# The separator between register-valued waits and the Pool queue's row gathers in the expert loops, with a slightly larger scratch tensor

A Trainium2 kernel in raw Bass, reviewed for correctness before it was run.

## The reference

~~~python
import jax, jax.numpy as jnp
from jax import lax
import numpy as np
D_MODEL = 1024
BATCH = 1
SEQ = 512
DEPTH = 1
HEAD_DIM = D_MODEL // 16
N_FOX_HEADS = 4
N_DIL_HEADS = 4
N_CONV_GROUPS = 4
N_POOL_GROUPS = 4
D_FOX = N_FOX_HEADS * HEAD_DIM
D_DIL = N_DIL_HEADS * HEAD_DIM
D_CONV = N_CONV_GROUPS * HEAD_DIM
D_POOL = N_POOL_GROUPS * HEAD_DIM
D_MIX = D_FOX + D_DIL + D_CONV + D_POOL
POOL_GROUP = D_POOL // N_POOL_GROUPS
IN_SIZES = (D_FOX, D_FOX, D_FOX, D_DIL, D_DIL, D_DIL, D_CONV, D_CONV, D_CONV, D_POOL, N_FOX_HEADS)
D_IN = sum(IN_SIZES)
Q_BLOCK = 128
DILATION_PATTERNS = ((128, 1), (512, 4), (2048, 16))
CONV_WIDTH = 3
POOL_WINDOWS = (2, 4, 8, 16)
N_EXPERTS = 16
N_EXPERT_GROUPS = 4
EXPERTS_PER_GROUP = N_EXPERTS // N_EXPERT_GROUPS
TOP_K = 2
D_EXPERT = D_MODEL // 2
ALPHA = (2 * DEPTH) ** 0.25
BETA = (8 * DEPTH) ** -0.25
LN_EPS = 1e-5
kernel_name = 'hybrid_fox_dilated_conv_pool_grouped_moe'
def layer_norm(x, g, b):
    xf = x.astype(jnp.float32)
    mu = jnp.mean(xf, axis=-1, keepdims=True)
    var = jnp.mean(jnp.square(xf - mu), axis=-1, keepdims=True)
    y = (xf - mu) * lax.rsqrt(var + LN_EPS) * g.astype(jnp.float32) + b.astype(jnp.float32)
    return y.astype(x.dtype)
def to_heads(t, n_heads):
    b, s, _ = t.shape
    return t.reshape(b, s, n_heads, HEAD_DIM).transpose(0, 2, 1, 3)
def from_heads(t):
    b, h, s, d = t.shape
    return t.transpose(0, 2, 1, 3).reshape(b, s, h * d)
def forgetting_attention(q, k, v, log_f):
    B, H, S, D = q.shape
    nb = S // Q_BLOCK
    c = jnp.cumsum(log_f, axis=-1)
    qb = q.reshape(B, H, nb, Q_BLOCK, D).transpose(2, 0, 1, 3, 4)
    cqb = c.reshape(B, H, nb, Q_BLOCK).transpose(2, 0, 1, 3)
    kpos = jnp.arange(S)
    scale = D ** -0.5
    def block(args):
        qi, ci, bi = args
        s = jnp.einsum('bhqd,bhkd->bhqk', qi, k).astype(jnp.float32) * scale
        s = s + (ci[..., :, None] - c[..., None, :])
        qpos = bi * Q_BLOCK + jnp.arange(Q_BLOCK)
        s = jnp.where(kpos[None, :] <= qpos[:, None], s, -jnp.inf)
        p = jax.nn.softmax(s, axis=-1)
        return jnp.einsum('bhqk,bhkd->bhqd', p.astype(v.dtype), v)
    out = lax.map(block, (qb, cqb, jnp.arange(nb)))
    return out.transpose(1, 2, 0, 3, 4).reshape(B, H, S, D)
def banded_window_attention(q, k, v, window):
    B, G, L, D = q.shape
    nb = -(-L // Q_BLOCK)
    Lp = nb * Q_BLOCK
    pad_end = ((0, 0), (0, 0), (0, Lp - L), (0, 0))
    pad_front = ((0, 0), (0, 0), (Q_BLOCK, 0), (0, 0))
    q = jnp.pad(q, pad_end)
    kp = jnp.pad(jnp.pad(k, pad_end), pad_front)
    vp = jnp.pad(jnp.pad(v, pad_end), pad_front)
    def banded(t):
        prev = t[:, :, :Lp].reshape(B, G, nb, Q_BLOCK, D)
        cur = t[:, :, Q_BLOCK:].reshape(B, G, nb, Q_BLOCK, D)
        return jnp.concatenate([prev, cur], axis=3)
    kb, vb = banded(kp), banded(vp)
    qb = q.reshape(B, G, nb, Q_BLOCK, D)
    s = jnp.einsum('bgnqd,bgnkd->bgnqk', qb, kb).astype(jnp.float32) * (D ** -0.5)
    qpos = jnp.arange(nb)[:, None] * Q_BLOCK + jnp.arange(Q_BLOCK)[None, :]
    kpos = jnp.arange(nb)[:, None] * Q_BLOCK - Q_BLOCK + jnp.arange(2 * Q_BLOCK)[None, :]
    dist = qpos[:, :, None] - kpos[:, None, :]
    valid = (dist >= 0) & (dist <= window) & (kpos[:, None, :] >= 0)
    s = jnp.where(valid, s, -jnp.inf)
    lse = jax.nn.logsumexp(s, axis=-1, keepdims=True)
    p = jnp.exp(s - lse)
    o = jnp.einsum('bgnqk,bgnkd->bgnqd', p.astype(v.dtype), vb)
    return o.reshape(B, G, Lp, D)[:, :, :L], lse[..., 0].reshape(B, G, Lp)[:, :, :L]
def dilated_attention(q, k, v):
    B, H, S, D = q.shape
    outs, lses = [], []
    for w, r in DILATION_PATTERNS:
        L = S // r
        def split(t):
            return t.reshape(B, H, L, r, D).transpose(0, 1, 3, 2, 4).reshape(B, H * r, L, D)
        o, lse = banded_window_attention(split(q), split(k), split(v), w // r)
        outs.append(o.reshape(B, H, r, L, D).transpose(0, 1, 3, 2, 4).reshape(B, H, S, D))
        lses.append(lse.reshape(B, H, r, L).transpose(0, 1, 3, 2).reshape(B, H, S))
    wts = jax.nn.softmax(jnp.stack(lses), axis=0)
    return jnp.einsum('pbhs,pbhsd->bhsd', wts.astype(q.dtype), jnp.stack(outs))
def short_conv_mixer(b_gate, c_gate, h, conv_w):
    u = c_gate * h
    y = lax.conv_general_dilated(u, conv_w[:, None, :], window_strides=(1,),
                                 padding=((CONV_WIDTH - 1, 0),),
                                 dimension_numbers=('NWC', 'WIO', 'NWC'),
                                 feature_group_count=u.shape[-1])
    return b_gate * y
def multiscale_pool_mixer(u, pool_w, pool_scale):
    B, S, C = u.shape
    uf = u.astype(jnp.float32)
    cs0 = jnp.pad(jnp.cumsum(uf, axis=1), ((0, 0), (1, 0), (0, 0)))
    t = jnp.arange(S)
    groups = []
    for gi, w in enumerate(POOL_WINDOWS):
        sl = slice(gi * POOL_GROUP, (gi + 1) * POOL_GROUP)
        c = cs0[:, :, sl]
        lagged = jnp.pad(c, ((0, 0), (w - 1, 0), (0, 0)))[:, :S]
        count = jnp.minimum(t + 1, w).astype(jnp.float32)[None, :, None]
        groups.append((c[:, 1:] - lagged) / count - uf[:, :, sl])
    p = jnp.stack(groups, axis=2).astype(u.dtype)
    y = jnp.einsum('bsgc,gcd->bsgd', p, pool_w).reshape(B, S, C)
    return y * pool_scale
def route(x2, w_router, router_bias):
    T = x2.shape[0]
    s = jax.nn.sigmoid((x2 @ w_router).astype(jnp.float32))
    sel = s + router_bias.astype(jnp.float32)
    grp = sel.reshape(T, N_EXPERT_GROUPS, EXPERTS_PER_GROUP)
    grp_score = jnp.sum(lax.top_k(grp, TOP_K)[0], axis=-1)
    best = jnp.argmax(grp_score, axis=-1)
    in_group = (jnp.arange(N_EXPERTS) // EXPERTS_PER_GROUP)[None, :] == best[:, None]
    _, idx = lax.top_k(jnp.where(in_group, sel, -jnp.inf), TOP_K)
    gate = jnp.take_along_axis(s, idx, axis=-1)
    gate = gate / jnp.sum(gate, axis=-1, keepdims=True)
    return jnp.sum(jax.nn.one_hot(idx, N_EXPERTS, dtype=jnp.float32) * gate[..., None], axis=1)
def moe_ffn(x, comb, w_gate, w_up, w_down):
    B, S, D = x.shape
    x2 = x.reshape(-1, D)
    out = jnp.zeros(x2.shape, jnp.float32)
    for e in range(N_EXPERTS):
        h = jax.nn.silu(x2 @ w_gate[e]) * (x2 @ w_up[e])
        out = out + comb[:, e:e + 1] * (h @ w_down[e]).astype(jnp.float32)
    return out.astype(x.dtype).reshape(B, S, D)
def setup_inputs(seed: int = 0) -> dict:
    key = jax.random.key(seed)
    ks = jax.random.split(key, 17)
    f32 = jnp.float32
    nrm = lambda k, shape: jax.random.normal(k, shape, f32)
    return {
        'x': nrm(ks[0], (BATCH, SEQ, D_MODEL)),
        'w_in': nrm(ks[1], (DEPTH, D_MODEL, D_IN)) * D_MODEL ** -0.5,
        'b_f': 2.0 + 0.1 * nrm(ks[2], (DEPTH, N_FOX_HEADS)),
        'conv_w': nrm(ks[3], (DEPTH, CONV_WIDTH, D_CONV)) * CONV_WIDTH ** -0.5,
        'pool_w': nrm(ks[4], (DEPTH, N_POOL_GROUPS, POOL_GROUP, POOL_GROUP)) * POOL_GROUP ** -0.5,
        'pool_scale': 1.0 + 0.02 * nrm(ks[5], (DEPTH, D_POOL)),
        'w_o': nrm(ks[6], (DEPTH, D_MIX, D_MODEL)) * (D_MIX ** -0.5 * BETA),
        'ln1_g': 1.0 + 0.02 * nrm(ks[7], (DEPTH, D_MODEL)),
        'ln1_b': 0.02 * nrm(ks[8], (DEPTH, D_MODEL)),
        'w_router': nrm(ks[9], (D_MODEL, N_EXPERTS)) * D_MODEL ** -0.5,
        'router_bias': 0.01 * nrm(ks[10], (N_EXPERTS,)),
        'w_gate': nrm(ks[11], (DEPTH, N_EXPERTS, D_MODEL, D_EXPERT)) * D_MODEL ** -0.5,
        'w_up': nrm(ks[12], (DEPTH, N_EXPERTS, D_MODEL, D_EXPERT)) * D_MODEL ** -0.5,
        'w_down': nrm(ks[13], (DEPTH, N_EXPERTS, D_EXPERT, D_MODEL)) * (D_EXPERT ** -0.5 * BETA),
        'ln2_g': 1.0 + 0.02 * nrm(ks[14], (DEPTH, D_MODEL)),
        'ln2_b': 0.02 * nrm(ks[15], (DEPTH, D_MODEL)),
    }
def reference(x, w_in, b_f, conv_w, pool_w, pool_scale, w_o, ln1_g, ln1_b,
              w_router, router_bias, w_gate, w_up, w_down, ln2_g, ln2_b):
    B, S, D = x.shape
    offsets = [int(o) for o in np.cumsum(IN_SIZES)[:-1]]
    for l in range(DEPTH):
        proj = x @ w_in[l]
        fq, fk, fv, dq, dk, dv, cb, cc, ch, pu, fl = jnp.split(proj, offsets, axis=-1)
        log_f = jax.nn.log_sigmoid((fl + b_f[l]).astype(jnp.float32)).transpose(0, 2, 1)
        ya = from_heads(forgetting_attention(to_heads(fq, N_FOX_HEADS), to_heads(fk, N_FOX_HEADS),
                                             to_heads(fv, N_FOX_HEADS), log_f))
        yb = from_heads(dilated_attention(to_heads(dq, N_DIL_HEADS), to_heads(dk, N_DIL_HEADS),
                                          to_heads(dv, N_DIL_HEADS)))
        yc = short_conv_mixer(cb, cc, ch, conv_w[l])
        yd = multiscale_pool_mixer(pu, pool_w[l], pool_scale[l])
        mix = jnp.concatenate([ya, yb, yc, yd], axis=-1) @ w_o[l]
        x = layer_norm(ALPHA * x + mix, ln1_g[l], ln1_b[l])
        comb = route(x.reshape(-1, D), w_router, router_bias)
        x = layer_norm(ALPHA * x + moe_ffn(x, comb, w_gate[l], w_up[l], w_down[l]), ln2_g[l], ln2_b[l])
    return x
_drawn_inputs = setup_inputs
def setup_inputs(seed=0):
    import zlib
    import numpy as np
    out = dict(_drawn_inputs(seed))
    spreads = {}
    factors = {'b_f': 26.32, 'pool_scale': 4.196, 'ln2_g': 8.275, 'ln2_b': 8.237}
    for name, (base, spread) in spreads.items():
        noise = np.random.default_rng([zlib.crc32(name.encode()), seed]).standard_normal(out[name].shape)
        drawn = base * np.exp(spread * noise) if base else spread * noise
        out[name] = __import__('jax').numpy.asarray(drawn.astype(out[name].dtype))
    for name, factor in factors.items():
        out[name] = (out[name] * factor).astype(out[name].dtype)
    return out
~~~

## The kernel before

This version passed the check below.

Parts that the change does not touch are left out, as marked.

~~~python
from contextlib import ExitStack
import numpy as np
import concourse.bass as bass
from concourse import mybir
F32 = mybir.dt.float32
BF16 = mybir.dt.bfloat16
I32 = mybir.dt.int32
U32 = mybir.dt.uint32
ALU = mybir.AluOpType
ACT = mybir.ActivationFunctionType
AX = mybir.AxisListType
P = 128
S = 512
D = 1024
NT = S // P
NC = D // P
HD = D // 16
GW = 4 * HD
NH = 8
E = 16
EG = 4
F = D // 2
NF = F // P
CAP = 96
CHUNKS = -(-S // CAP)
EROWS = CHUNKS * CAP
PATTERNS = ((128, 1), (512, 4), (2048, 16))
WINDOWS = (2, 4, 8, 16)
ALPHA = 2.0 ** 0.25
EPS = 1e-5
NEG = -1e30
SPLIT = 640
OFF = [P * (i * (i + 1) // 2) for i in range(NT)]
PROBS = P * (NT * (NT + 1) // 2)
BLOCKS = ["fq", "fk", "fv", "dq", "dk", "dv", "pu", "cc", "ch", "cb"]
BLOCK_COL = dict(fq=0, fk=1, fv=2, dq=3, dk=4, dv=5, cb=6, cc=7, ch=8, pu=9)
NSLOT = 6
UNITS0 = [("fq", 0), ("fq", 1), ("fk", 0), ("fk", 1), ("fv", 0), ("fv", 1)]
FILL = [[("dq", 0), ("dq", 1)], [("dk", 0), ("dk", 1)], [("dv", 0), ("dv", 1)], [("pu", 0), ("pu", 1)],
        [("cc", 0), ("ch", 0)], [("cb", 0), ("cc", 1)], [("ch", 1), ("cb", 1)], []]
UNITS = UNITS0 + [u for f in FILL for u in f] + [("pool", 0), ("pool", 1)]
NX = 2 * NT
ON_DVE = ("fv", "dv", "ch", "cb")
def unit_engine(n):
    if n < NX:
        return "dve" if n % 2 else "act"
    return "dve" if UNITS[n - NX][0] in ON_DVE else "act"
def unit_count(n):
    return sum(unit_engine(m) == unit_engine(n) for m in range(n + 1))
def unit_no(u):
    return NX + UNITS.index(u)
C_IDENT = 0
C_TRI = C_IDENT + P
C_DIL = C_TRI + P
C_UP = C_DIL + S
C_POOL = C_UP + S
C_LOW = C_POOL + 34
C_ROW = C_LOW + 16
C_TOK = C_ROW + E
NCONST = C_TOK + 1 + NT
def constants():
    c = np.zeros((P, NCONST), np.float32)
    q, k = np.arange(P)[:, None], np.arange(P)[None, :]
    c[:, C_IDENT:C_IDENT + P] = q == k
    c[:, C_TRI:C_TRI + P] = np.where(k <= q, 0.0, NEG)
    for b in range(NT):
        dist = q + P * (NT - 1 - b) - k
        n = sum(((dist >= 0) & (dist % r == 0) & (dist // r <= w // r)).astype(np.int64) for w, r in PATTERNS)
        c[:, C_DIL + P * b:C_DIL + P * (b + 1)] = np.where(n > 0, np.log(np.maximum(n, 1)), NEG)
    c[:, C_UP:C_UP + S] = np.arange(S)[None, :] >= q
    for t in range(2):
        for half in range(2):
            w = WINDOWS[2 * t + half]
            rows = slice(64 * half, 64 * half + 64)
            c[rows, C_POOL + 16 * t:C_POOL + 16 * t + 16] = 1.0 / np.minimum(np.arange(16) + 1, w)
            c[rows, C_POOL + 32 + t] = 1.0 / w
    c[:, C_LOW:C_LOW + 16] = (np.arange(4)[None, :] < np.arange(4)[:, None]).reshape(1, 16)
    c[:, C_ROW:C_ROW + E] = EROWS * np.arange(E)
    c[:, C_TOK] = np.arange(P)
    c[:, C_TOK + 1:C_TOK + 1 + NT] = P * np.arange(NT)
    selectors = np.repeat(np.eye(4, dtype=np.float32), P, axis=1)
    return c, selectors, np.broadcast_to(np.arange(EROWS, dtype=np.float32), (P, EROWS)).copy()
def build(nc, x, w_in, b_f, conv_w, pool_w, pool_scale, w_o, ln1_g, ln1_b, w_router, router_bias,
          w_gate, w_up, w_down, ln2_g, ln2_b, consts, selectors, slot_numbers, out):
    x1_rows = nc.dram_tensor("x1_rows", [S, D], F32, kind="Internal").ap()
    y_rows = nc.dram_tensor("y_rows", [E * EROWS, D], F32, kind="Internal").ap()
    x_v = x.rearrange("a (t p) d -> (a t) p d", p=P)
    out_v = out.rearrange("a (t p) d -> (a t) p d", p=P)
    w_in_v = w_in.rearrange("l (c p) n -> p (l c) n", p=P)
    w_o_v = w_o.rearrange("l (c p) n -> p (l c) n", p=P)
    w_gate_v = w_gate.rearrange("l e (p c) n -> (l e) p (c n)", c=NC)
    w_up_v = w_up.rearrange("l e (p c) n -> (l e) p (c n)", c=NC)
    w_down_v = w_down.rearrange("l e (c p) n -> (l e) p c n", p=P)
    w_router_v = w_router.rearrange("(p c) n -> p c n", c=NC)
    x1_rows_v = x1_rows.rearrange("(t p) d -> t p d", p=P)
    with ExitStack() as ctx:
        def sb(name, shape, dt=F32):
            return ctx.enter_context(nc.sbuf_tensor(name, shape, dt))
        def sem(name):
            return ctx.enter_context(nc.semaphore(name))
        WREG = NC * F
        wbuf = sb("wbuf", [P, 6 * WREG])
        x_sb = sb("x_sb", [P, NT, D])
        ln_gb = sb("ln_gb", [P, 2, D])
        heads_region = sb("heads_region", [P, NH * S])
        v_region = sb("v_region", [P, 2 * NT * GW])
        probs_region = sb("probs_region", [P, 4 * PROBS])
        cbc_region = sb("cbc_region", [P, 2 * S])
        mix_region = sb("mix_region", [P, NC * S])
        local_region = sb("local_region", [P, 2082])
        osb_region = sb("osb_region", [P, 2 * NT * P])
        cst = sb("cst", [P, NCONST])
        small = sb("small", [P, 1424])
        gate_w = [wbuf[:, 3 * b * WREG:(3 * b + 1) * WREG].rearrange("p (c n) -> p c n", c=NC) for b in range(2)]
        up_w = [wbuf[:, (3 * b + 1) * WREG:(3 * b + 2) * WREG].rearrange("p (c n) -> p c n", c=NC) for b in range(2)]
        down_w = [wbuf[:, (3 * b + 2) * WREG:(3 * b + 3) * WREG].rearrange("p (c n) -> p c n", c=NF)
                  for b in range(2)]
        in_w = [wbuf[:, s * NC * GW:(s + 1) * NC * GW].rearrange("p (c n) -> p c n", c=NC) for s in range(NSLOT)]
        o_w = wbuf[:, 3 * WREG:5 * WREG].rearrange("p (c n) -> p c n", c=NC)
        xT = wbuf[:, 5 * WREG:6 * WREG].rearrange("p (c s) -> p c s", c=NC)
        qkT = heads_region[:, :].rearrange("p (m s) -> p m s", m=NH)
        v_sb = v_region[:, :].rearrange("p (g t n) -> p g t n", g=2, t=NT)
        probs = [probs_region[:, b * PROBS:(b + 1) * PROBS] for b in range(2)]
        probsT = [probs_region[:, (2 + b) * PROBS:(3 + b) * PROBS] for b in range(2)]
        cbc = [cbc_region[:, b * S:(b + 1) * S] for b in range(2)]
        mixT = mix_region[:, :].rearrange("p (c s) -> p c s", c=NC)
        osb = [osb_region[:, b * NT * P:(b + 1) * NT * P].rearrange("p (t n) -> p t n", t=NT) for b in range(2)]
        conv_c = local_region[:, 0:512]
        conv_u = local_region[:, 512:512 + 514]
        pool_u = [local_region[:, 1026 + 528 * c:1554 + 528 * c] for c in range(2)]
        pool_a, pool_b = ln_gb[:, 0, 0:528], ln_gb[:, 1, 0:528]
        cT = mix_region[0:4, 2 * S:3 * S]
        select_head = mix_region[0:4, 3 * S:4 * S]
        x1p = heads_region[:, :].rearrange("p (t c q) -> p t c q", t=NT, c=NC)
        x1T = probs_region[:, 0:NC * S].rearrange("p (c s) -> p c s", c=NC)
        xg = [v_region[:, b * D:(b + 1) * D] for b in range(2)]
        xgT = local_region[:, 0:NC * CAP].rearrange("p (c s) -> p c s", c=NC)
        act_g = local_region[:, 768:768 + NF * CAP]
        hT = local_region[:, 1152:1152 + NF * CAP]
        y_sb = [mix_region[:, b * D:(b + 1) * D] for b in range(2)]
        onehot = [osb_region[:, b * 192:(b + 1) * 192].bitcast(BF16).rearrange("p (t s) -> p t s", t=NT)
                  for b in range(2)]
        slots = cbc_region[:, 0:EROWS]
        ya = [probs_region[:, (2 * b) * D:(2 * b + 1) * D] for b in range(2)]
        yb = [probs_region[:, (2 * b + 1) * D:(2 * b + 2) * D] for b in range(2)]
        ident = cst[:, C_IDENT:C_IDENT + P]
        tri = cst[:, C_TRI:C_TRI + P]
        dil = cst[:, C_DIL:C_DIL + S]
        upper = cst[:, C_UP:C_UP + S]
        at = [0]
        def piece(n):
            at[0] += n
            return small[:, at[0] - n:at[0]]
        w_f = piece(NC * 4).rearrange("p (c n) -> p c n", c=NC)
        bf_b = piece(4)
        conv_k = piece(6).rearrange("p (c k) -> p c k", c=2)
        pool_s = piece(2)
        pool_wd = piece(2 * P).rearrange("p (c n) -> p c n", c=2)
        router_w = piece(NC * E).rearrange("p (c n) -> p c n", c=NC)
        rbias = piece(E)
        eps = piece(1)
        z_f = piece(16)
        az_f = piece(16)
        ls_f = piece(16)
        c_col = piece(16)
        peak = piece(4 * NH)
        npeak = piece(4 * NH)
        total = piece(4 * NH)
        rtotal = piece(4 * NH)
        stats = piece(12)
        moments = piece(2 * NT)
        lnv = piece(NT)
        r0 = piece(NT)
        nwt = piece(4)
        rstd = piece(NT)
        nmr = piece(NT)
        sg = piece(64)
        sel = piece(64)
        rank = piece(64)
        inpair = piece(64)
        chosen = piece(64)
        first = piece(64)
        tmp64 = piece(64)
        posm = piece(64)
        gscore = piece(16)
        grank = piece(16)
        gates = piece(2 * NT)
        gsum = piece(NT)
        yrow_f = piece(2 * NT)
        yrow = piece(2 * NT).bitcast(U32)
        idx = [piece(1).bitcast(U32) for _ in range(2)]
        most_f = piece(1)
        most = piece(1).bitcast(I32)
        at[0] += at[0] % 2
        chosen_b = piece(32).bitcast(BF16)
        upper_b = piece(64).bitcast(BF16)
        ones_b = piece(64).bitcast(BF16)
        tok_b = piece(4).bitcast(BF16)
        cmp_a = osb_region[:, 512:768]
        cmp_b = osb_region[:, 768:1024]
        bank = [ctx.enter_context(nc.psum_tensor(f"bank{b}", [P, 512], F32)) for b in range(8)]
        unit_bank = bank[0:2]
        score_bank = bank[2:4]
        turn_bank = bank[4:6]
        head_bank = bank[6]
        misc_bank = bank[7]
        logit_bank = bank[6]
        count_bank = bank[7]
        g_bank, u_bank, xg_bank, y_bank, idx_bank = bank[0], bank[1], bank[2:4], bank[4:6], bank[6]
        x_in = [sem(f"x_in{t}") for t in range(NT)]
        ident_in, wf_in, consts_in, select_in = sem("ident_in"), sem("wf_in"), sem("consts_in"), sem("select_in")
        bf_in, chan_in, router_in = sem("bf_in"), sem("chan_in"), sem("router_in")
        poolw_in, ln1_in, ln2_in, slots_in, wo_in = (sem("poolw_in"), sem("ln1_in"), sem("ln2_in"), sem("slots_in"),
                                                     sem("wo_in"))
        block_in = [sem(f"block_in_{b}") for b in BLOCKS]
        gate_in = [sem(f"gate_in{b}") for b in range(2)]
        up_in = [sem(f"up_in{b}") for b in range(2)]
        down_in = [sem(f"down_in{b}") for b in range(2)]
        unit_full, unit_act, unit_dve = sem("unit_full"), sem("unit_act"), sem("unit_dve")
        fl_full, az_ready, sp_ready, ls_ready = sem("fl_full"), sem("az_ready"), sem("sp_ready"), sem("ls_ready")
        cum_full, cum_act = sem("cum_full"), sem("cum_act")
        bias_ready = sem("bias_ready")
        score_full, peak_ready, exp_ready = sem("score_full"), sem("peak_ready"), sem("exp_ready")
        turn_full, turn_dve, turn_act = sem("turn_full"), sem("turn_dve"), sem("turn_act")
        head_full, head_dve = sem("head_full"), sem("head_dve")
        pair_full, pair_act = sem("pair_full"), sem("pair_act")
        pads_ready, pool_ready = sem("pads_ready"), sem("pool_ready")
        wo_full, wo_free = sem("wo_full"), sem("wo_free")
        var_ready, rsq_ready, ln_half, x1_dve, x1_pool, x1p_ready = (
            sem("var_ready"), sem("rsq_ready"), sem("ln_half"), sem("x1_dve"), sem("x1_pool"), sem("x1p_ready"))
        x1_out = sem("x1_out")
        x1t_full, x1t_act, x1t_dve = sem("x1t_full"), sem("x1t_act"), sem("x1t_dve")
        logit_full, esig_ready, chosen_ready, count_full = (sem("logit_full"), sem("esig_ready"),
                                                            sem("chosen_ready"), sem("count_full"))
        tok_ready, yrow_ready, most_ready, ax_ready = (sem("tok_ready"), sem("yrow_ready"), sem("most_ready"),
                                                       sem("ax_ready"))
        onehot_ready, idx_full, idx_ready = sem("onehot_ready"), sem("idx_full"), sem("idx_ready")
        rows_in = [sem(f"rows_in{b}") for b in range(2)]
        xg_full, xg_act, xg_dve = sem("xg_full"), sem("xg_act"), sem("xg_dve")
        g_full, eg_ready, silu_ready, u_full, h_ready = (sem("g_full"), sem("eg_ready"), sem("silu_ready"),
                                                         sem("u_full"), sem("h_ready"))
        y_full, y_act, y_dve = sem("y_full"), sem("y_act"), sem("y_dve")
        y_out = [sem(f"y_out{b}") for b in range(2)]
        m_step = {n: sem(f"more_{n}") for n in ("onehot", "idx_full", "idx", "rows", "xg_full", "xg", "g_full", "eg",
                                                "u_full", "h", "y_full", "y", "out", "gate_in", "up_in", "down_in",
                                                "dve", "onehot_pe")}
        ya_in = [sem(f"ya_in{b}") for b in range(2)]
        yb_in = [sem(f"yb_in{b}") for b in range(2)]
        fin_var, fin_rsq, fin_norm, fin_g, fin_ready = (sem("fin_var"), sem("fin_rsq"), sem("fin_norm"),
                                                        sem("fin_g"), sem("fin_ready"))
        fin_sum = sem("fin_sum")
        out_done = [sem(f"out_done{b}") for b in range(2)]
        dve_step, act_step, pool_step = sem("dve_step"), sem("act_step"), sem("pool_step")
        npeak_ready = sem("npeak_ready")
        def unit_emptied(eng, n):
            eng.wait_ge(unit_act if unit_engine(n) == "act" else unit_dve, unit_count(n))
        def wait_apart(eng, tally, signal, value):
            eng.wait_ge(signal, value)
            eng.reg_add(tally, tally, 1)
        def experts(eng, body):
            with eng.Fori(0, E // 2 - 1) as i:
                for b in range(2):
                    body(i * 2 + b, i, b, True, True)
            body(E - 2, E // 2 - 1, 0, True, False)
            body(E - 1, E // 2 - 1, 1, False, False)
        def more_chunks(eng, body, after=None):
            eng.wait_ge(most_ready, 1)
            peak_rows = eng.value_load(most[0:1, :], min_val=0, max_val=S)
            with eng.If(peak_rows > CAP):
                with eng.Fori(0, E) as e:
                    with eng.Fori(1, CHUNKS) as j:
                        body(e, j, e * (CHUNKS - 1) + (j - 1))
                if after:
                    after()
        block = ctx.enter_context(nc.Block())
        @block.sync
        def _(sp):
            for t in range(NT):
                sp.dma_start(x_sb[:, t, :], x_v[t]).then_inc(x_in[t], 16)
                if t == 0:
                    sp.dma_start(ident, consts[:, C_IDENT:C_IDENT + P]).then_inc(ident_in, 16)
            sp.dma_start(w_f, w_in_v[:, :, 10 * GW:10 * GW + 4]).then_inc(wf_in, 16)
            def load_block(n):
                col = BLOCK_COL[BLOCKS[n]] * GW
                sp.dma_start(in_w[n % NSLOT], w_in_v[:, :, col:col + GW]).then_inc(block_in[n], 16)
            def block_multiplied(n):
                sp.wait_ge(unit_full, unit_no((BLOCKS[n], 1)) + 1)
            load_block(0)
            load_block(1)
            sp.dma_start(bf_b, b_f.broadcast_to([P, 4])).then_inc(bf_in, 16)
            sp.dma_start(select_head, selectors).then_inc(select_in, 16)
            sp.dma_start(cst[:, P:], consts[:, P:]).then_inc(consts_in, 16)
            for n in range(2, NSLOT):
                load_block(n)
            for c in range(2):
                for k in range(3):
                    sp.dma_start(conv_k[:, c, k:k + 1],
                                 conv_w[0, k, c * P:(c + 1) * P].rearrange("(p a) -> p a", a=1)).then_inc(chan_in, 16)
                sp.dma_start(pool_s[:, c:c + 1],
                             pool_scale[0, c * P:(c + 1) * P].rearrange("(p a) -> p a", a=1)).then_inc(chan_in, 16)
            sp.wait_ge(pads_ready, 1)
            for g in range(4):
                r = 64 * (g % 2)
                sp.dma_start(pool_wd[r:r + 64, g // 2, r:r + 64], pool_w[0, g]).then_inc(poolw_in, 16)
            sp.dma_start(router_w, w_router_v).then_inc(router_in, 16)
            sp.dma_start(rbias, router_bias.rearrange("(a n) -> a n", a=1).broadcast_to([P, E]))\
                .then_inc(router_in, 16)
            for n in range(NSLOT, len(BLOCKS)):
                block_multiplied(n - NSLOT)
                load_block(n)
            sp.dma_start(o_w, w_o_v).then_inc(wo_in, 16)
            sp.wait_ge(pool_ready, 2)
            sp.dma_start(ln_gb[:, 0, :], ln1_g.broadcast_to([P, D])).then_inc(ln1_in, 16)
            sp.dma_start(ln_gb[:, 1, :], ln1_b.broadcast_to([P, D])).then_inc(ln1_in, 16)
            block_multiplied(len(BLOCKS) - 1)
            sp.dma_start(gate_w[0].rearrange("p c n -> p (c n)"), w_gate_v[0]).then_inc(gate_in[0], 16)
            sp.dma_start(up_w[0].rearrange("p c n -> p (c n)"), w_up_v[0]).then_inc(up_in[0], 16)
            sp.dma_start(down_w[0], w_down_v[0]).then_inc(down_in[0], 16)
            sp.dma_start(down_w[1], w_down_v[1]).then_inc(down_in[1], 16)
            sp.wait_ge(wo_full, 1)
            sp.dma_start(slots, slot_numbers).then_inc(slots_in, 16)
            for t in range(NT):
                sp.wait_ge(x1p_ready, t + 1)
                sp.dma_start(x1_rows_v[t], x1p[:, t].rearrange("p c q -> p (c q)")).then_inc(x1_out, 16)
            sp.dma_start(gate_w[1].rearrange("p c n -> p (c n)"), w_gate_v[1]).then_inc(gate_in[1], 16)
            sp.dma_start(up_w[1].rearrange("p c n -> p (c n)"), w_up_v[1]).then_inc(up_in[1], 16)
            sp.wait_ge(x1_dve, NT)
            sp.wait_ge(x1_pool, NT)
            sp.dma_start(ln_gb[:, 0, :], ln2_g.broadcast_to([P, D])).then_inc(ln2_in, 16)
            sp.dma_start(ln_gb[:, 1, :], ln2_b.broadcast_to([P, D])).then_inc(ln2_in, 16)
            def expert(e, i, b, ahead1, ahead2):
                if ahead2:
                    sp.wait_ge(g_full, e + 1)
                    sp.dma_start(gate_w[b].rearrange("p c n -> p (c n)"),
# ... lines 335 to 365 left out
        def _(pe):
# ... lines 367 to 589 left out
            pe.wait_ge(rows_in[0], 16)
            turn_rows(xg[0]).then_inc(xg_full, 1)
            def expert(e, i, b, ahead1, ahead2):
                pe.wait_ge(xg_act, e + 1)
# ... lines 594 to 602 left out
                if ahead1:
                    pe.wait_ge(rows_in[1 - b], i * 16 + 16 * (b + 1))
                    turn_rows(xg[1 - b]).then_inc(xg_full, 1)
                pe.wait_ge(down_in[b], i * 16 + 16)
                pe.wait_ge(h_ready, e + 1)
# ... lines 608 to 611 left out
            def more(e, j, n):
                pe.wait_ge(m_step["onehot"], n + 1)
                token_numbers(idx_bank[0:CAP, 0:1], onehot[0]).then_inc(m_step["idx_full"], 1)
                pe.wait_ge(m_step["rows"], 16 * (n + 1))
                turn_rows(xg[0]).then_inc(m_step["xg_full"], 1)
                pe.wait_ge(m_step["xg"], n + 1)
                pe.wait_ge(m_step["gate_in"], 16 * (n + 1))
# ... lines 619 to 629 left out
        def _(dve):
# ... lines 631 to 728 left out
            def rsqrt_refined(t):
# ... lines 730 to 735 left out
                done(nc.vector.tensor_tensor(rstd[:, t:t + 1], nwt[:, 2:3], r, ALU.mult))
            def shift(t, signal):
                nc.vector.scalar_tensor_tensor(out=nmr[:, t:t + 1], in0=moments[:, 2 * t:2 * t + 1], scalar=-1.0,
                                               in1=rstd[:, t:t + 1], op0=ALU.mult, op1=ALU.mult).then_inc(signal, 1)
            def moments_of(src, t, signal):
                for half in range(2):
                    done(nc.vector.bn_stats(stats[:, 6 * half:6 * half + 6], src[:, half * 512:(half + 1) * 512]))
                nc.vector.bn_aggr(moments[:, 2 * t:2 * t + 2], stats).then_inc(signal, 1)
            def first_norm(t):
                dve.wait_ge(wo_full, t + 1)
# ... lines 746 to 813 left out
            def number_rows(e, b):
                dve.wait_ge(idx_full, e + 1)
                nc.vector.tensor_copy(idx[b][0:CAP, :], idx_bank[0:CAP, 0:1]).then_inc(idx_ready, 1)
            dve.wait_ge(slots_in, 16)
            for b in range(2):
# ... lines 819 to 822 left out
            nc.vector.tensor_copy(most[0:1, :], most_f[0:1, :]).then_inc(most_ready, 1)
            dve.wait_ge(xg_full, 1)
            nc.vector.tensor_copy(xgT[:, 4:8, :], xg_bank[1][:, 0:4 * CAP].rearrange("p (c s) -> p c s", c=4))\
                .then_inc(xg_dve, 1)
# ... lines 827 to 848 left out
            PER = 2
# ... lines 850 to 855 left out
            def expert(e, i, b, ahead1, ahead2):
# ... lines 857 to 867 left out
                if ahead1:
                    dve.wait_ge(xg_full, e + 2)
                    nc.vector.tensor_copy(xgT[:, 4:8, :], xg_bank[1][:, 0:4 * CAP]
                                          .rearrange("p (c s) -> p c s", c=4)).then_inc(xg_dve, 1)
# ... lines 872 to 876 left out
            def more(e, j, n):
                mark_slots(e, onehot[0], j * CAP).then_inc(m_step["onehot"], 1)
                dve.wait_ge(m_step["idx_full"], n + 1)
                nc.vector.tensor_copy(idx[0][0:CAP, :], idx_bank[0:CAP, 0:1]).then_inc(m_step["idx"], 1)
                dve.wait_ge(m_step["xg_full"], n + 1)
                for k in range(2):
                    ins = nc.vector.tensor_copy(xgT[:, 4 * k:4 * k + 4, :], xg_bank[k][:, 0:4 * CAP]
# ... lines 884 to 919 left out
        def _(act):
# ... lines 921 to 973 left out
                if k == 3:
                    empty_sums(2)
                if k == 5:
                    empty_sums(3)
            for h in range(NH):
                for i in range(NT):
                    s = NT * h + i
                    n = (i + 1) * P
                    p = probs[h % 2][:, OFF[i]:OFF[i] + n]
                    act.wait_ge(npeak_ready, s + 1)
                    nc.scalar.activation(p, p, ACT.Exp, bias=npeak[:, s:s + 1],
                                         accum_out=total[:, s:s + 1]).then_inc(exp_ready, 1)
                if h <= 1:
                    empty_sums(4 + h)
                for u in FILL[h]:
                    if unit_engine(unit_no(u)) == "act":
                        empty_unit(u)
                act.wait_ge(turn_full, NT * (h + 1))
                if h >= 2:
                    act.wait_ge(head_full, h - 1)
                nc.scalar.copy(probsT[h % 2][:, OFF[3]:OFF[3] + NT * P], turn_bank[1][:, :]).then_inc(turn_act, 1)
                if h and h % 2 == 0:
                    m = h // 2 - 1
                    act.wait_ge(pair_full, m + 1)
                    nc.scalar.copy(mixT[:, m, :], misc_bank[:, :]).then_inc(pair_act, 1)
            empty_unit(("pool", 0))
            empty_unit(("pool", 1))
            act.wait_ge(pair_full, 4)
            nc.scalar.copy(mixT[:, 3, :], misc_bank[:, :]).then_inc(pair_act, 1)
            def rsqrt(t, ready, signal):
                act.wait_ge(ready, t + 1)
                done(nc.scalar.activation(lnv[:, t:t + 1], moments[:, 2 * t + 1:2 * t + 2], ACT.Ln, bias=eps))
                nc.scalar.activation(r0[:, t:t + 1], lnv[:, t:t + 1], ACT.Exp, scale=-0.5).then_inc(signal, 1)
            def empty_x1(t):
                act.wait_ge(x1t_full, t + 1)
                nc.scalar.copy(x1T[:, 0:4, t * P:(t + 1) * P],
                               turn_bank[0][:, :].rearrange("p (c q) -> p c q", c=4)).then_inc(x1t_act, 1)
            for t in range(NT):
                rsqrt(t, var_ready, rsq_ready)
                act.wait_ge(x1_dve, t + 1)
                act.wait_ge(x1_pool, t + 1)
                nc.scalar.copy(x1p[:, t], x_sb[:, t, :].rearrange("p (q c) -> p c q", c=NC)).then_inc(x1p_ready, 1)
                if t:
                    empty_x1(t - 1)
            empty_x1(NT - 1)
            act.wait_ge(logit_full, NT)
            nc.scalar.activation(sg, logit_bank[:, 0:64], ACT.Exp, scale=-1.0).then_inc(esig_ready, 1)
            act.wait_ge(xg_full, 1)
            nc.scalar.copy(xgT[:, 0:4, :], xg_bank[0][:, 0:4 * CAP].rearrange("p (c s) -> p c s", c=4))\
                .then_inc(xg_act, 1)
            def expert(e, i, b, ahead1, ahead2):
                act.wait_ge(g_full, e + 1)
                act.wait_ge(h_ready, e)
                nc.scalar.activation(act_g, g_bank[:, 0:NF * CAP], ACT.Exp, scale=-1.0).then_inc(eg_ready, 1)
                if ahead1:
                    act.wait_ge(xg_full, e + 2)
                    nc.scalar.copy(xgT[:, 0:4, :], xg_bank[0][:, 0:4 * CAP]
                                   .rearrange("p (c s) -> p c s", c=4)).then_inc(xg_act, 1)
                act.wait_ge(y_full, e + 1)
                act.wait_ge(y_out[b], i * 16)
                nc.scalar.copy(y_sb[b][0:CAP, 0:512], y_bank[0][0:CAP, :]).then_inc(y_act, 1)
            experts(act, expert)
            def more(e, j, n):
                act.wait_ge(m_step["g_full"], n + 1)
                nc.scalar.activation(act_g, g_bank[:, 0:NF * CAP], ACT.Exp, scale=-1.0).then_inc(m_step["eg"], 1)
            act.wait_ge(h_ready, E)
            more_chunks(act, more)
            for t in range(NT):
                rsqrt(t, fin_var, fin_rsq)
                act.wait_ge(fin_sum, t + 1)
                nc.scalar.activation(ya[t % 2], ya[t % 2], ACT.Identity, scale=rstd[:, t:t + 1],
                                     bias=nmr[:, t:t + 1]).then_inc(fin_norm, 1)
        @block.gpsimd
        def _(pool):
            steps = [0]
            tally = pool.alloc_register("tally")
            pool.reg_mov(tally, 0)
            def done(ins):
                steps[0] += 1
                ins.then_inc(pool_step, 1)
                pool.wait_ge(pool_step, steps[0])
            done(nc.gpsimd.memset(pool_wd, 0.0))
            done(nc.gpsimd.memset(conv_u[:, 0:2], 0.0))
            for c in range(2):
                done(nc.gpsimd.memset(pool_u[c][:, 0:16], 0.0))
            done(nc.gpsimd.memset(pool_a[:, 0:16], 0.0))
            nc.gpsimd.memset(pool_b[:, 0:16], 0.0).then_inc(pads_ready, 1)
            pool.wait_ge(consts_in, 16)
            for h in range(4):
                pool.wait_ge(cum_act, 3 + h)
                if h >= 2:
                    pool.wait_ge(turn_full, NT * (h - 1))
                for i in range(NT):
                    p = probs[h % 2][:, OFF[i]:OFF[i] + (i + 1) * P]
                    done(nc.gpsimd.tensor_scalar(p, cbc[h % 2][:, 0:(i + 1) * P], c_col[:, 4 * i + h:4 * i + h + 1],
                                                 None, ALU.add))
                    ins = nc.gpsimd.tensor_tensor(p[:, i * P:(i + 1) * P], p[:, i * P:(i + 1) * P], tri, ALU.add)
                    if i < NT - 1:
                        done(ins)
                ins.then_inc(bias_ready, 1)
            def doubled(dst, src, w, rows=slice(0, P)):
                done(nc.gpsimd.tensor_tensor(dst[rows, 16:528], src[rows, 16:528], src[rows, 16 - w:528 - w], ALU.add))
            rc = cst[:, C_POOL:C_POOL + 32].rearrange("p (c k) -> p c k", c=2)
            low, high = slice(0, 64), slice(64, P)
            for c in range(2):
                pool.wait_ge(unit_act, unit_count(unit_no(("pu", c))))
                doubled(pool_a, pool_u[c], 1)
                if c == 0:
                    doubled(pool_b, pool_a, 2, high)
                else:
                    doubled(pool_b, pool_a, 2)
                    doubled(pool_a, pool_b, 4)
                    doubled(pool_b, pool_a, 8, high)
                for rows, sums in ((low, pool_a), (high, pool_b)):
                    done(nc.gpsimd.tensor_tensor(sums[rows, 16:32], sums[rows, 16:32], rc[rows, c, :], ALU.mult))
                    done(nc.gpsimd.tensor_scalar(sums[rows, 32:528], sums[rows, 32:528],
                                                 cst[rows, C_POOL + 32 + c:C_POOL + 33 + c], None, ALU.mult))
                    ins = nc.gpsimd.tensor_tensor(pool_u[c][rows, 16:528], sums[rows, 16:528],
                                                  pool_u[c][rows, 16:528], ALU.subtract)
                    if rows is low:
                        done(ins)
                ins.then_inc(pool_ready, 1)
                pool.wait_ge(pool_ready, c + 1)
            pool.wait_ge(ln1_in, 32)
            for t in range(NT):
                pool.wait_ge(ln_half, 2 * t + 2)
                v = x_sb[:, t, SPLIT:D]
                done(nc.gpsimd.tensor_tensor(v, v, ln_gb[:, 0, SPLIT:D], ALU.mult))
                nc.gpsimd.tensor_tensor(v, v, ln_gb[:, 1, SPLIT:D], ALU.add).then_inc(x1_pool, 1)
            def gather(dst, rows, numbers, signal):
                nc.gpsimd.indirect_dma_start(dst, None, rows, bass.IndirectOffsetOnAxis(ap=numbers, axis=0))\
                    .then_inc(signal, 16)
            pool.wait_ge(x1_out, 16 * NT)
            for b in range(2):
                pool.wait_ge(idx_ready, b + 1)
                gather(xg[b][0:CAP, :], x1_rows, idx[b][0:CAP, :], rows_in[b])
            def expert(e, i, b, ahead1, ahead2):
                if ahead2:
                    pool.wait_ge(idx_ready, e + 3)
                    wait_apart(pool, tally, xg_full, e + 1)
                    gather(xg[b][0:CAP, :], x1_rows, idx[b][0:CAP, :], rows_in[b])
            experts(pool, expert)
            def more(e, j, n):
                wait_apart(pool, tally, m_step["idx"], n + 1)
                gather(xg[0][0:CAP, :], x1_rows, idx[0][0:CAP, :], m_step["rows"])
                pool.wait_ge(m_step["out"], 16 * (n + 1))
            pool.wait_ge(y_out[0], 16 * (E // 2))
            pool.wait_ge(y_out[1], 16 * (E // 2))
            more_chunks(pool, more)
            pool.wait_ge(yrow_ready, 1)
            def gather_results(t):
                b = t % 2
                if t >= 2:
                    pool.wait_ge(out_done[b], 16 * (t // 2))
                    pool.wait_ge(fin_var, t - 1)
                gather(ya[b], y_rows, yrow[:, t:t + 1], ya_in[b])
                gather(yb[b], y_rows, yrow[:, NT + t:NT + t + 1], yb_in[b])
            gather_results(0)
            gather_results(1)
            pool.wait_ge(ln2_in, 32)
            for t in range(NT):
                pool.wait_ge(fin_norm, t + 1)
                nc.gpsimd.tensor_tensor(ya[t % 2], ya[t % 2], ln_gb[:, 0, :], ALU.mult).then_inc(fin_g, 1)
                if 1 <= t <= NT - 2:
                    gather_results(t + 1)
_INS = ["x", "w_in", "b_f", "conv_w", "pool_w", "pool_scale", "w_o", "ln1_g", "ln1_b", "w_router", "router_bias",
        "w_gate", "w_up", "w_down", "ln2_g", "ln2_b"]
def kernel(**inputs):
    import numpy as _np
    import concourse.bacc as _bacc
    from concourse import mybir as _mybir
    from concourse.bass_utils import run_bass_kernel_spmd as _run
    nc = _bacc.Bacc("TRN2", target_bir_lowering=False, num_devices=1)
    arrays, args = {}, []
    given = [(n, _np.ascontiguousarray(inputs[n])) for n in _INS]
    given += list(zip(["consts", "selectors", "slot_numbers"], constants()))
    for name, a in given:
        arrays[f"in_{name}_dram"] = a
        args.append(nc.dram_tensor(f"in_{name}_dram", a.shape, _mybir.dt.from_np(a.dtype), kind="ExternalInput").ap())
    out = nc.dram_tensor("out_0_dram", (1, S, D), F32, kind="ExternalOutput").ap()
    build(nc, *args, out)
    r = _run(nc, [arrays], core_ids=[0])
    return r.results[0]["out_0_dram"]
~~~

## The change

In the expert loops the Pool engine waits on a semaphore whose target depends on the loop index, then starts an indirect gather of token rows. The wait is meant to stay a separate step and not be folded into the gather. The earlier code did this with a dummy register addition. This version drops the register and increments a dedicated semaphore, `gathers_begun`, after the wait, and it widens the `small` scratch tensor by four columns.

~~~diff
--- before.py
+++ after.py
@@ -109,9 +109,9 @@
         mix_region = sb("mix_region", [P, NC * S])
         local_region = sb("local_region", [P, 2082])
         osb_region = sb("osb_region", [P, 2 * NT * P])
         cst = sb("cst", [P, NCONST])
-        small = sb("small", [P, 1424])
+        small = sb("small", [P, 1428])
         gate_w = [wbuf[:, 3 * b * WREG:(3 * b + 1) * WREG].rearrange("p (c n) -> p c n", c=NC) for b in range(2)]
         up_w = [wbuf[:, (3 * b + 1) * WREG:(3 * b + 2) * WREG].rearrange("p (c n) -> p c n", c=NC) for b in range(2)]
         down_w = [wbuf[:, (3 * b + 2) * WREG:(3 * b + 3) * WREG].rearrange("p (c n) -> p c n", c=NF)
                   for b in range(2)]
@@ -251,13 +251,11 @@
         fin_sum = sem("fin_sum")
         out_done = [sem(f"out_done{b}") for b in range(2)]
         dve_step, act_step, pool_step = sem("dve_step"), sem("act_step"), sem("pool_step")
         npeak_ready = sem("npeak_ready")
+        gathers_begun = sem("gathers_begun")
         def unit_emptied(eng, n):
             eng.wait_ge(unit_act if unit_engine(n) == "act" else unit_dve, unit_count(n))
-        def wait_apart(eng, tally, signal, value):
-            eng.wait_ge(signal, value)
-            eng.reg_add(tally, tally, 1)
         def experts(eng, body):
             with eng.Fori(0, E // 2 - 1) as i:
                 for b in range(2):
                     body(i * 2 + b, i, b, True, True)
@@ -1045,10 +1043,8 @@
                                      bias=nmr[:, t:t + 1]).then_inc(fin_norm, 1)
         @block.gpsimd
         def _(pool):
             steps = [0]
-            tally = pool.alloc_register("tally")
-            pool.reg_mov(tally, 0)
             def done(ins):
                 steps[0] += 1
                 ins.then_inc(pool_step, 1)
                 pool.wait_ge(pool_step, steps[0])
@@ -1099,8 +1095,11 @@
                 pool.wait_ge(ln_half, 2 * t + 2)
                 v = x_sb[:, t, SPLIT:D]
                 done(nc.gpsimd.tensor_tensor(v, v, ln_gb[:, 0, SPLIT:D], ALU.mult))
                 nc.gpsimd.tensor_tensor(v, v, ln_gb[:, 1, SPLIT:D], ALU.add).then_inc(x1_pool, 1)
+            def wait_apart(signal, value):
+                pool.wait_ge(signal, value)
+                pool.sem_inc(gathers_begun, 1)
             def gather(dst, rows, numbers, signal):
                 nc.gpsimd.indirect_dma_start(dst, None, rows, bass.IndirectOffsetOnAxis(ap=numbers, axis=0))\
                     .then_inc(signal, 16)
             pool.wait_ge(x1_out, 16 * NT)
@@ -1109,13 +1108,13 @@
                 gather(xg[b][0:CAP, :], x1_rows, idx[b][0:CAP, :], rows_in[b])
             def expert(e, i, b, ahead1, ahead2):
                 if ahead2:
                     pool.wait_ge(idx_ready, e + 3)
-                    wait_apart(pool, tally, xg_full, e + 1)
+                    wait_apart(xg_full, e + 1)
                     gather(xg[b][0:CAP, :], x1_rows, idx[b][0:CAP, :], rows_in[b])
             experts(pool, expert)
             def more(e, j, n):
-                wait_apart(pool, tally, m_step["idx"], n + 1)
+                wait_apart(m_step["idx"], n + 1)
                 gather(xg[0][0:CAP, :], x1_rows, idx[0][0:CAP, :], m_step["rows"])
                 pool.wait_ge(m_step["out"], 16 * (n + 1))
             pool.wait_ge(y_out[0], 16 * (E // 2))
             pool.wait_ge(y_out[1], 16 * (E // 2))
~~~

## The check

The check is the build for the chip, then a run in the instruction-level simulator with its race detector on. The run must end, and the outputs must be finite and agree with the reference within bounds. The ways it can end:

A. it passes
B. a data race: two accesses to the same memory (SBUF, PSUM or DRAM) that nothing orders, a PSUM bank conflict among them
C. a semaphore race: a wait that different increments can meet, or an increment or clear that is not ordered with a wait and can change what the wait sees
D. deadlock or hang: instructions wait on each other for ever, whether the build finds the cycle, the simulator stops, or the run times out
E. NaN or inf turns up in an output or on the way
F. wrong values: finite, but they differ from the reference by more than the check allows
G. a read of memory that was never written or still holds another tile's data, or an access out of bounds
H. the build refuses the kernel: no space, an operand or instruction that the hardware rules do not allow, or a check of the builder such as low-precision accumulation
I. the chip stops the program with an error

## The review, before the run

The dataflow is unchanged. What differs is one sequencer step between a wait and a gather, one more semaphore, one register fewer and 16 more bytes per partition.

**Order around the gather.** `xg[b]` is written by the gather and read by PE in `turn_rows(xg[b])`. The next write must follow that read, and `wait_apart(xg_full, e + 1)` still waits for the transpose of expert `e`. `pool.sem_inc(gathers_begun, 1)` and then the gather follow in Pool program order. If the builder folds the wait into the next instruction, it lands on the increment, which still stands before the gather. The increment cannot simply vanish into the gather, which already carries `.then_inc(signal, 16)`.

**Index columns.** `idx[b]` is written by DVE in `number_rows` and signalled by `idx_ready`. The unchanged `pool.wait_ge(idx_ready, e + 3)` covers it. In `more`, `wait_apart(m_step["idx"], n + 1)` keeps its old target.

**Counts.** The `Fori` makes seven trips of two bodies, so `e` runs 0 to 13 with `ahead2` true. That is 14 gathers plus the two issued before the loop, or 16. `idx_ready` is asked for at most 13 + 3 = 16, and `xg_full` for at most 14. The two tail bodies have `ahead2` false and issue nothing. The change alters no increment of either semaphore.

**The new semaphore.** Only Pool raises `gathers_begun`, and no line waits on it. The PSUM page of the Trainium skill warns that an increment on a sequencer instruction does not signal completion of earlier engine work. Here nothing treats it as such. No wait can be met by a wrong increment. The count is 14, plus at most 16 × 5 = 80 in the overflow path, so 94 at most.

**Semaphore budget.** Counting the declarations gives 126 before, with `m_step` contributing 18, and 127 now. The Trainium skill overview gives 256 per core, which leaves wide room for reserved ones. The new one is declared last, so the kernel's other named semaphores keep their order.

**Space.** The twelve SBUF tensors summed to 52,985 fp32 columns, or 211,940 bytes; with 1428 the sum is 211,956. The SBUF page of the Trainium skill puts the usable space at about 208 KiB, which is 212,992 bytes. About 1 KB remains, enough for alignment padding. The `piece` calls end at column 1418, so neither 1424 nor 1428 is exceeded. `at[0] += at[0] % 2` moves 1253 to 1254 as before, so no view shifts. The four new columns are never read.

**Names and scope.** The shared `wait_apart(eng, tally, ...)` is gone, and the local version is defined before `expert` and `more` use it. Both visible calls have the new signature. No visible `tally` remains. A call in an omitted part would raise a NameError, but such a call would have needed its own register on that engine, and none is shown.

**Overflow path.** It is entered on `peak_rows > CAP`. Mean load is 1024 / 16 = 64 rows against 96, so it may not run, but it is built either way. `sem_inc` inside `If` and nested `Fori` has a constant operand and needs no loop value.

**Numerics and PSUM.** No arithmetic, layout, bank or dtype is touched.

**Least trusted place.** This is `pool.sem_inc(gathers_begun, 1)` after a wait with a register target. It depends on the builder offering that call, accepting a register wait folded into an increment, and not merging it into the indirect DMA. Elsewhere the kernel already puts register-valued waits before instructions that increment by a constant, for example ACT's `act.wait_ge(y_full, e + 1)` ahead of a copy with `.then_inc(y_act, 1)`. That combination is therefore accepted.

Chances: A 84%, B 2%, C 3%, D 2%, E 0.5%, F 1%, G 0.5%, H 6%, I 1%.

Forecast: A

## The result

The version passed the check.

## An earlier try

An earlier version of this change failed with a data race:

~~~text
RaceCondition: Single-core race (core 0)
WRITE(small) without proper synchronization with prior op WRITE(small) which is Pool instruction #73, but this WRITE is only synchronized with Pool instructions through #70.
Prior Instruction I-2939 :  PL TensorTensor wait:S[xg_full]>=R[Pool_tmp_2936] out=[dt.float32@small_set+1254:[[1428, 1], [1, 1]]] in=[dt.float32@small_set+1253:[[1428, 1], [1, 1]], dt.float32@small_set+1253:[[1428, 1], [1, 1]]] op=AluOpType.add 
Current Instruction I-2949 :  PL TensorTensor wait:S[xg_full]>=R[Pool_tmp_2946] out=[dt.float32@small_set+1254:[[1428, 1], [1, 1]]] in=[dt.float32@small_set+1253:[[1428, 1], [1, 1]], dt.float32@small_set+1253:[[1428, 1], [1, 1]]] op=AluOpType.add 
~~~

From that version to this one:

~~~diff
--- before.py
+++ after.py
@@ -185,19 +185,18 @@
         gscore = piece(16)
         grank = piece(16)
         gates = piece(2 * NT)
         gsum = piece(NT)
         yrow_f = piece(2 * NT)
         yrow = piece(2 * NT).bitcast(U32)
         idx = [piece(1).bitcast(U32) for _ in range(2)]
         most_f = piece(1)
         most = piece(1).bitcast(I32)
-        idle = piece(2)
         at[0] += at[0] % 2
         chosen_b = piece(32).bitcast(BF16)
         upper_b = piece(64).bitcast(BF16)
         ones_b = piece(64).bitcast(BF16)
         tok_b = piece(4).bitcast(BF16)
         cmp_a = osb_region[:, 512:768]
         cmp_b = osb_region[:, 768:1024]
         bank = [ctx.enter_context(nc.psum_tensor(f"bank{b}", [P, 512], F32)) for b in range(8)]
         unit_bank = bank[0:2]
@@ -247,18 +246,19 @@
                                                 "dve", "onehot_pe")}
         ya_in = [sem(f"ya_in{b}") for b in range(2)]
         yb_in = [sem(f"yb_in{b}") for b in range(2)]
         fin_var, fin_rsq, fin_norm, fin_g, fin_ready = (sem("fin_var"), sem("fin_rsq"), sem("fin_norm"),
                                                         sem("fin_g"), sem("fin_ready"))
         fin_sum = sem("fin_sum")
         out_done = [sem(f"out_done{b}") for b in range(2)]
         dve_step, act_step, pool_step = sem("dve_step"), sem("act_step"), sem("pool_step")
         npeak_ready = sem("npeak_ready")
+        gathers_begun = sem("gathers_begun")
         def unit_emptied(eng, n):
             eng.wait_ge(unit_act if unit_engine(n) == "act" else unit_dve, unit_count(n))
         def experts(eng, body):
             with eng.Fori(0, E // 2 - 1) as i:
                 for b in range(2):
                     body(i * 2 + b, i, b, True, True)
             body(E - 2, E // 2 - 1, 0, True, False)
             body(E - 1, E // 2 - 1, 1, False, False)
         def more_chunks(eng, body, after=None):
@@ -1043,19 +1043,18 @@
                                      bias=nmr[:, t:t + 1]).then_inc(fin_norm, 1)
         @block.gpsimd
         def _(pool):
             steps = [0]
             def done(ins):
                 steps[0] += 1
                 ins.then_inc(pool_step, 1)
                 pool.wait_ge(pool_step, steps[0])
             done(nc.gpsimd.memset(pool_wd, 0.0))
-            done(nc.gpsimd.memset(idle, 0.0))
             done(nc.gpsimd.memset(conv_u[:, 0:2], 0.0))
             for c in range(2):
                 done(nc.gpsimd.memset(pool_u[c][:, 0:16], 0.0))
             done(nc.gpsimd.memset(pool_a[:, 0:16], 0.0))
             nc.gpsimd.memset(pool_b[:, 0:16], 0.0).then_inc(pads_ready, 1)
             pool.wait_ge(consts_in, 16)
             for h in range(4):
                 pool.wait_ge(cum_act, 3 + h)
                 if h >= 2:
@@ -1093,19 +1092,19 @@
                 pool.wait_ge(pool_ready, c + 1)
             pool.wait_ge(ln1_in, 32)
             for t in range(NT):
                 pool.wait_ge(ln_half, 2 * t + 2)
                 v = x_sb[:, t, SPLIT:D]
                 done(nc.gpsimd.tensor_tensor(v, v, ln_gb[:, 0, SPLIT:D], ALU.mult))
                 nc.gpsimd.tensor_tensor(v, v, ln_gb[:, 1, SPLIT:D], ALU.add).then_inc(x1_pool, 1)
             def wait_apart(signal, value):
                 pool.wait_ge(signal, value)
-                nc.gpsimd.tensor_tensor(idle[0:1, 1:2], idle[0:1, 0:1], idle[0:1, 0:1], ALU.add)
+                pool.sem_inc(gathers_begun, 1)
             def gather(dst, rows, numbers, signal):
                 nc.gpsimd.indirect_dma_start(dst, None, rows, bass.IndirectOffsetOnAxis(ap=numbers, axis=0))\
                     .then_inc(signal, 16)
             pool.wait_ge(x1_out, 16 * NT)
             for b in range(2):
                 pool.wait_ge(idx_ready, b + 1)
                 gather(xg[b][0:CAP, :], x1_rows, idx[b][0:CAP, :], rows_in[b])
             def expert(e, i, b, ahead1, ahead2):
                 if ahead2:
~~~

## Why

The change replaces a step that touches only a register by one that touches only a semaphore. Neither gives the race detector a memory access to judge.

**The separator.** After `pool.wait_ge(signal, value)` comes `pool.sem_inc(gathers_begun, 1)`, and then the gather. Pool takes these in program order, so the gather still comes behind the wait. The earlier try decides what matters here. It had `nc.gpsimd.tensor_tensor(idle[0:1, 1:2], idle[0:1, 0:1], idle[0:1, 0:1], ALU.add)` in the same place.

That dummy add wrote column 1254 of `small` each time it ran, and carried no `.then_inc`. Its output was never read, but it was still a write. The detector reported two such writes, both in instructions that wait on `xg_full`, so both from the expert path: the first was Pool instruction #73, and the second was synchronized only through #70.

Program order on Pool did not count as order between them. The GPSIMD page of the Trainium skill agrees in kind: completion gates only what waits on the instruction's semaphore. The hazard that page describes is between different cores, though, and both adds write partition 0. The wait each add carried was for PE's transposes, and no increment told of the add itself.

Passing the add through `done` would not have been a sound repair (not run). `steps[0]` advances once per traced body, while the `Fori` repeats that body seven times. From the second trip on, the wait would already be met.

**The wait is folded.** The message prints `PL TensorTensor wait:S[xg_full]>=R[Pool_tmp_2936]`. The register-valued wait was attached to the instruction after it. How it is emitted around `sem_inc` is not shown, but either form stands before the gather.

**`xg[b]`.** The gather for expert `e + 2` overwrites what PE transposed for expert `e`. `wait_apart(xg_full, e + 1)` is met only after `turn_rows` has run `e + 1` times. With `e` alone as the target, that wait by itself would not cover `turn_rows` for expert `e` (not run).

**`idx[b]`.** `pool.wait_ge(idx_ready, e + 3)` asks for the column numbers of expert `e + 2`. The largest target is 16, one per expert, so no wait exceeds what arrives.

**`gathers_begun`.** Only Pool raises it: 14 times in the expert loop, and at most 80 more in the overflow path. No line waits on it, so it can be neither met too early nor missed. Raising a semaphore that some wait reads would have been a different change.

**Space.** The pieces of `small` end at column 1418, so 1424 already sufficed. With the two `idle` columns of the earlier try they would have ended at 1420, which also fits. The width of 1428 appears in the earlier try's message and is now only spare. The total of 211,956 bytes per partition built.

**What is not settled.** No run shows the kernel with the separator left out, so whether the gather needs the wait held apart is open. It is also not shown whether any expert exceeded `CAP`, so the `more` path may have been built and not executed.

## On a chip

The pass does not show whether a chip needs the wait kept apart from the gather; nothing shown settles that. An increment on the sequencer says nothing about earlier engine work having completed (the PSUM page of the Trainium skill), but by the code no wait reads `gathers_begun`, so that gap has nothing to act on here.

## The review in hindsight

The forecast was right. The deciding step was "Only Pool raises `gathers_begun`, and no line waits on it", together with the unchanged targets on `xg_full` and `idx_ready`. A separator that touches no memory and feeds no wait leaves mainly the build to doubt, and the review placed its doubt there. Its guess that the wait could fold into the next instruction is borne out by the earlier try's message.

One inference was loose: "That combination is therefore accepted." It reasoned from `act.wait_ge(y_full, e + 1)` ahead of a ScalarE copy. That copy is an engine instruction, while `sem_inc` is a semaphore operation on the sequencer. In the code `act.wait_ge(y_out[b], i * 16)` also stands between that wait and the copy. The example shows that register-valued waits build, but not that one may precede a bare `sem_inc`.

The review rightly found that the four new columns are never read.

## What to carry to other kernels

A dummy instruction put in only to separate two steps is still judged by what it writes. If it stores to memory inside a loop and nothing waits for its completion, the race detector can count two of its runs as an unordered pair of writes, even on one engine and even if the value is never read. Prefer a separator without a memory operand, and check that any semaphore it raises is read by no wait.
